# A change to a kernel

A Trainium2 kernel in raw Bass. Each change is traced through the code before it is run; then its result is given, and at the end why.

## The inputs

From the reference program:

~~~python
D_MODEL = 1024
BATCH = 1
SEQ = 512
DEPTH = 1
GRID_W = 64
CTX_LEN = 256
D_A = D_MODEL
HEAD_A = 64
H_A = D_A // HEAD_A
R_W = 64
R_A = 64
R_G = 128
SHIFT_W = 3
GN_EPS = 64e-5
D_B = D_MODEL
CHUNK = 128
G_B = 8
C_B = D_B // G_B
N_EXP = 16
CAP_FACTOR = 2
D_FF = 2 * D_MODEL
N_RWKV = 3 * D_A + 2 * R_W + 2 * R_A + R_G
N_IN = N_RWKV + 2 * D_B + 2 * D_MODEL
ALPHA = (2 * DEPTH) ** 0.25
BETA = (8 * DEPTH) ** -0.25
LN_EPS = 1e-5
_first_inputs = first_inputs
_narrow_inputs = first_inputs
DEPTH_2 = 2
N_EVEN = (DEPTH_2 + 1) // 2
N_ODD = DEPTH_2 // 2
EPS = 1e-6
DA_HEADS = 4
DA_HEAD_DIM = 64
DA_WIDTH = DA_HEADS * 2 * DA_HEAD_DIM
Q_BLOCK = 128
T5_BUCKETS = 32
T5_MAX_DIST = 128
LRU_WIDTH = D_MODEL // 2
LRU_BLOCKS = 8
LRU_BLOCK = LRU_WIDTH // LRU_BLOCKS
CONV_W = 4
CONV_PAD = (2, 1)
LRU_C = 8.0
EVEN_IN = 4 * DA_WIDTH + 2 * LRU_WIDTH
EVEN_MIX = DA_WIDTH + LRU_WIDTH
NA_HEADS = 16
NA_HEAD_DIM = 64
NA_WIDTH = NA_HEADS * NA_HEAD_DIM
NA_WIN_R = 8
NA_WIN_C = 16
def setup_inputs(seed=0):
    out = dict(first_inputs(seed))
    for name, value in second_inputs(seed + 1).items():
        if name != "x":
            out[name + "_2"] = value
    return out
def setup_inputs(seed=0):
    import zlib
    import numpy as np
    out = dict(_drawn_inputs(seed))
    spreads = {}
    factors = {'ada_b_2': 6.959,
     'norm_g_2': 8.0,
     'final_g_2': 8.519,
     't5_table_2': 8.0,
     'da_lam_2': 8.0,
     'da_subln_g_2': 8.0,
     'lru_conv_b_2': 8.0,
     'lru_w_a_2': 3.358,
     'lru_b_a_2': 47.69,
     'lru_b_x_2': 8.0,
     'na_rpb_2': 8.0}
    for name, (base, spread) in spreads.items():
        noise = np.random.default_rng([zlib.crc32(name.encode()), seed]).standard_normal(out[name].shape)
        drawn = base * np.exp(spread * noise) if base else spread * noise
        out[name] = __import__('jax').numpy.asarray(drawn.astype(out[name].dtype))
    for name, factor in factors.items():
        out[name] = (out[name] * factor).astype(out[name].dtype)
    return out
~~~

## The kernel

This version passes the check below. Parts that the changes do not touch are left out, as marked.

~~~python
from contextlib import ExitStack
import concourse.bass as bass
import numpy as np
from concourse import mybir
F32 = mybir.dt.float32
ALU = mybir.AluOpType
ACT = mybir.ActivationFunctionType
AX = mybir.AxisListType
P = 128
T, TC, D = 512, 256, 1024
TA = T + TC
KT = D // P
NX, NC_ = T // P, TC // P
NT = NX + NC_
HEAD = 64
# ... lines 16 to 19 left out
N_EXP, CAP, D_FF = 16, 64, 2048
class Steps:
    def __init__(self, eng, sem, base=0):
        self.eng, self.sem, self.base, self.n = eng, sem, base, 0
    def then(self, ins):
        self.n += 1
        return ins.then_inc(self.sem, 1)
    def settle(self):
        self.eng.wait_ge(self.sem, self.base + self.n)
    def last(self, ins):
        self.then(ins)
        self.settle()
class Core:
    def __init__(self, nc, A, stack):
        self.nc, self.A, self.stack = nc, A, stack
        self.bank = [stack.enter_context(nc.psum_tensor(f"bank{i}", [P, 512], F32)) for i in range(8)]
        self.ident = self.sb("ident", [P, P])
# ... lines 37 to 45 left out
    def hold(self, eng, name):
        eng.sem_inc(self.held[name], 1)
    def sb(self, name, shape, stack=None):
        return (stack or self.stack).enter_context(self.nc.sbuf_tensor(name, shape, F32))
    def sem(self, name):
        return self.nc.alloc_semaphore(name)
# ... lines 52 to 57 left out
def stage_constants(k):
    nc, A = k.nc, k.A
    zeroed, loaded, turned, copied = (k.sem("const_" + x) for x in "zeroed loaded turned copied".split())
# ... lines 61 to 112 left out
        self.used, self.row_moved, self.turned, self.added = (k.sem(f"{name}_{x}") for x in "used row_moved turned added".split())
# ... lines 114 to 152 left out
def stage_modulated_norm(k, hT):
    nc, A = k.nc, k.A
    RING = 4
    names = "c_in x_in pad_made c_silu sel_made stats std normed turned moved_x moved_c scaled".split()
    S = {n: k.sem("n1_" + n) for n in names}
    own_d, own_p = k.sem("n1_dve"), k.sem("n1_pool")
# ... lines 159 to 240 left out
    for dst, z, n in parts:
        own.then(dve.tensor_scalar(dst, z, w[1], None, ALU.mult))
    own.settle()
    for dst, z, n in parts:
        own.then(dve.scalar_tensor_tensor(dst[:, 1:n], z[:, 0:n - 1], w[0], dst[:, 1:n], ALU.mult, ALU.add))
    own.settle()
    for dst, z, n in parts:
# ... lines 248 to 251 left out
    loaded, mm, shift_done = (k.sem("lr_" + x) for x in "loaded mm shift_done".split())
# ... lines 253 to 296 left out
def scan_masks(k, s):
    nc = k.nc
    m = dict(
        cum=k.sb("m_cum", [P, 2, P], s),
        pair=k.sb("m_pair", [P, 2, P], s),
# ... lines 302 to 304 left out
    made = k.sem("mask_made")
# ... lines 306 to 344 left out
def stage_scan(k, hT, th, da, sg, ya, spare):
    nc, A = k.nc, k.A
    bank = k.bank
# ... lines 348 to 351 left out
    S = {n: k.sem("scan_" + n) for n in names}
    own_d, own_p = k.sem("scan_dve"), k.sem("scan_pool")
    OWN_D, OWN_P = 23, 13
    start_at_one(nc, S)
    with ExitStack() as s:
# ... lines 357 to 385 left out
        X = k.sb("X", [P, 2, 2, 2, P], s)
# ... lines 387 to 413 left out
        def _(sp):
# ... lines 415 to 429 left out
            def columns(j):
                for i in range(3):
                    load(wj[:, :, i, :], w_rkv[:, :, i, j, :], "w_loaded")
# ... lines 433 to 449 left out
        def _(pe):
# ... lines 451 to 526 left out
            half = [slice(0, HEAD), slice(HEAD, P)]
# ... lines 528 to 571 left out
            def project(j, piece):
                b, i, lo, n, o = GEMMS[piece // 2]
                if piece == 0:
                    pe.wait_ge(S["w_loaded"], 1 + (j + 1) * 48)
                    pe.wait_ge(S["sig_done"], 1 + j * 3 + 3)
                    pe.wait_ge(S["a_done"], 1 + j * 3 + 3)
                for c in range(4 * (piece % 2), 4 * (piece % 2) + 4):
                    last = mm(bank[b][:, o:o + n], wj[:, c, i, :], hT[:, c, lo:lo + n], start=(c == 0), stop=(c == KT - 1))
                if piece % 2:
                    last.then_inc(S["gemm"], 1)
# ... lines 582 to 785 left out
        def _(pool):
            tt = pool.tensor_tensor
# ... lines 788 to 814 left out
        def _(dve):
            tt, stt, ts = dve.tensor_tensor, dve.scalar_tensor_tensor, dve.tensor_scalar
# ... lines 817 to 841 left out
            with dve.Fori(0, KT) as j:
# ... lines 843 to 898 left out
                def mask(n, l):
# ... lines 900 to 931 left out
                        dve.tensor_copy(pm[:, i, 0, :], bank[4 + i][:, 0:P]).then_inc(S["p_done"], 1)
# ... lines 933 to 955 left out
def stage_merge(k, hT, ya, x1):
    nc, A = k.nc, k.A
    bank = k.bank
    RING = 3
# ... lines 960 to 974 left out
    S = {n: k.sem("mg_" + n) for n in names}
    w_loaded = [k.sem(f"mg_w{i}") for i in range(RING)]
    own_d = k.sem("mg_dve")
    with ExitStack() as s, nc.Block() as block:
# ... lines 979 to 1066 left out
        def _(act):
            for i, (kind, n, _) in enumerate(outs):
# ... lines 1069 to 1071 left out
                if kind == "v":
                    dst, fn = v[:, n % NX, n // NX * 512:n // NX * 512 + 512], ACT.Gelu
                elif kind == "u":
                    dst, fn = u[:, n, :], ACT.Gelu
                else:
                    dst, fn = gates[:, n, :], ACT.Sigmoid
# ... lines 1078 to 1142 left out
def norm_rows(dve, own, x, st, mv, rs, stats, std, n_std, center=True):
# ... lines 1144 to 1151 left out
EX_RING = 6
EX_CHUNKS = 4 * (D_FF // 512) + 2 * (D_FF // 512)
# ... lines 1154 to 1162 left out
def stage_route(k, x1, xn, aff, rank, sc2, ring, w_in):
    nc, A, bank = k.nc, k.A, k.bank
    names = "w_in stats std normed turned moved logits shifted e_done aff_done a_turned a_moved stored spread lt_made".split()
    S = {n: k.sem("rt_" + n) for n in names}
    own_d, own_p = k.sem("rt_dve"), k.sem("rt_pool")
    affinity = nc.dram_tensor("affinity_dram", [N_EXP, T], F32).ap()
    with ExitStack() as s, nc.Block() as block:
        w = k.sb("router_w", [P, KT, N_EXP], s)
        hT = k.sb("h2T", [P, KT, T], s)
# ... lines 1172 to 1175 left out
        top = k.sb("rt_top", [P, NX], s)
        total = k.sb("rt_total", [P, NX], s)
# ... lines 1178 to 1197 left out
        def _(act):
            act.wait_ge(S["stats"], NX + 1)
            act.activation(rs[:], mv[:, :, 1], ACT.Sqrt, bias=eps[:, 0:1]).then_inc(S["std"], 1)
            for j in range(0, KT, 2):
                act.wait_ge(S["turned"], j + 1)
                act.activation(hT[:, j, :], bank[j % 4][:], ACT.Identity, scale=sc2[:, j:j + 1],
                               bias=k.mod[:, 3 * KT + j, 0:1]).then_inc(S["moved"], 1)
# ... lines 1205 to 1213 left out
        def _(pe):
            for j in range(KT):
                if j >= 4:
                    pe.wait_ge(S["moved" if j % 2 == 0 else "normed"], (j // 2 - 1) if j % 2 == 0 else NX + j // 2 - 1)
# ... lines 1218 to 1221 left out
                last.then_inc(S["turned"], 1)
            pe.wait_ge(S["w_in"], 16)
            pe.wait_ge(S["moved"], KT // 2)
# ... lines 1225 to 1229 left out
            last.then_inc(S["logits"], 1)
# ... lines 1231 to 1236 left out
        def _(dve):
# ... lines 1238 to 1244 left out
            for j in range(1, KT, 2):
                dve.wait_ge(S["turned"], j + 1)
                dve.tensor_scalar(hT[:, j, :], bank[j % 4][:], sc2[:, j:j + 1], k.mod[:, 3 * KT + j, 0:1],
                                  ALU.mult, ALU.add).then_inc(S["normed"], 1)
            dve.wait_ge(S["logits"], 1)
            logits = bank[4][:, 0:NX * N_EXP].rearrange("p (n e) -> p n e", n=NX)
# ... lines 1251 to 1253 left out
            dve.wait_ge(S["e_done"], NX)
# ... lines 1255 to 1277 left out
def stage_experts(k, x1, xn, aff, rank, sc2, ring, w_in):
    nc, A, bank = k.nc, k.A, k.bank
    PAIRS, RING, CHUNKS, NF = N_EXP // 2, EX_RING, EX_CHUNKS, D_FF // 512
# ... lines 1281 to 1283 left out
    S = {n: k.sem("ex_" + n) for n in names}
    used = k.sem("ex_used")
    silu_done = k.sem("ex_silu_done")
    own_d = k.sem("ex_dve")
# ... lines 1288 to 1290 left out
    with ExitStack() as s, nc.Block() as block:
# ... lines 1292 to 1311 left out
        def _(sp):
# ... lines 1313 to 1325 left out
            sp.wait_ge(used, PAIRS * CHUNKS)
# ... lines 1327 to 1409 left out
        def _(act):
            with act.Fori(0, PAIRS) as q:
                for half in range(2):
                    act.wait_ge(S["gathered"], 1 + q * 2 + half + 1)
# ... lines 1414 to 1418 left out
                for f in range(NF):
                    act.wait_ge(used, q * CHUNKS + 4 * f + 2)
                    act.wait_ge(S["hid_made"], 1 + (q * NF + f - 1 if f else q * NF))
                    act.activation(sil[:, f % 2, :], bank[f % 2][:], ACT.Silu).then_inc(silu_done, 1)
                    if f:
                        act.wait_ge(S["hid_turned"], 1 + q * NF + f)
                        act.activation(hidT[:, 4 * f - 4:4 * f, :].rearrange("p a c -> p (a c)"), bank[4][:],
                                       ACT.Copy).then_inc(S["hidT_made"], 1)
                act.wait_ge(S["hid_turned"], 1 + q * NF + NF)
                act.activation(hidT[:, 4 * NF - 4:4 * NF, :].rearrange("p a c -> p (a c)"), bank[4][:],
                               ACT.Copy).then_inc(S["hidT_made"], 1)
                act.wait_ge(used, q * CHUNKS + CHUNKS)
                for h in range(2):
                    act.activation(y[:, 512 * h:512 * h + 512], bank[5 + h][:], ACT.Copy).then_inc(S["y_moved"], 1)
            act.wait_ge(S["stats"], 1 + NX + 1)
            act.activation(rs[:], mv[:, :, 1], ACT.Sqrt, bias=eps[:, 0:1]).then_inc(S["std"], 1)
        @block.vector
        def _(dve):
# ... lines 1437 to 1474 left out
            dve.wait_ge(S["added"], 1 + 8 * PAIRS)
# ... lines 1476 to 1492 left out
DA_HEADS, LRU_C, LAM_INIT = 4, 8.0, 0.8 - 0.6
# ... lines 1494 to 1499 left out
def stage_rms_mod(k, x, hT, layer):
    nc, bank = k.nc, k.bank
    base = 48 + 24 * layer
    S = {n: k.sem(f"rms{layer}_" + n) for n in "eps_made square std normed turned moved_d moved_a gain_made".split()}
    own_d = k.sem(f"rms{layer}_dve")
    with ExitStack() as s, nc.Block() as block:
# ... lines 1506 to 1510 left out
        def _(act):
            for n in range(NX):
                act.activation(xn[:, n, :], x[:, n, :], ACT.Square, accum_out=ss[:, n:n + 1]).then_inc(S["square"], 1)
            act.wait_ge(S["square"], NX)
            act.wait_ge(S["eps_made"], 1)
            act.activation(ss[:], ss[:], ACT.Sqrt, scale=1.0 / D, bias=eps[:, 0:1]).then_inc(S["std"], 1)
            act.wait_ge(S["gain_made"], 1)
            for j in range(0, KT, 2):
                act.wait_ge(S["turned"], j + 1)
                act.activation(hT[:, j, :], bank[j % 4][:], ACT.Identity, scale=gain[:, j:j + 1],
                               bias=k.mod[:, base + j, 2:3]).then_inc(S["moved_a"], 1)
        @block.tensor
        def _(pe):
            for j in range(KT):
# ... lines 1525 to 1530 left out
                last.then_inc(S["turned"], 1)
        @block.vector
        def _(dve):
# ... lines 1534 to 1542 left out
            for j in range(1, KT, 2):
                dve.wait_ge(S["turned"], j + 1)
                dve.tensor_scalar(hT[:, j, :], bank[j % 4][:], gain[:, j:j + 1], k.mod[:, base + j, 2:3],
                                  ALU.mult, ALU.add).then_inc(S["moved_d"], 1)
def stage_project_out(k, mixT, x, w_out, layer):
    nc, bank = k.nc, k.bank
    base = 48 + 24 * layer + 2 * KT
    S = {n: k.sem(f"po{layer}_" + n) for n in "w0_in w1_in diag_made row_mm row_moved made gated".split()}
    own_d = k.sem(f"po{layer}_dve")
    with ExitStack() as s, nc.Block() as block:
# ... lines 1553 to 1577 left out
        def _(dve):
            own = Steps(dve, own_d)
            for j in range(KT):
                dve.tensor_scalar(diag[:, j, :], k.ident[:], k.mod[:, base + j, 2:3], None, ALU.mult).then_inc(S["diag_made"], 1)
# ... lines 1582 to 1592 left out
def stage_even_mixer(k, hT, mixT):
    nc, A, bank = k.nc, k.A, k.bank
# ... lines 1595 to 1597 left out
    S = {n: k.sem("ev_" + n) for n in names}
    w_loaded = [k.sem(f"ev_w{i}") for i in range(6)]
    own_d, own_p = k.sem("ev_dve"), k.sem("ev_pool")
    OWN_D, OWN_P = 27, 3
# ... lines 1602 to 1606 left out
    with ExitStack() as s, nc.Block() as block:
# ... lines 1608 to 1610 left out
        bias = k.sb("t5_bias", [P, DA_HEADS, 7 * P], s)
# ... lines 1612 to 1624 left out
        kk = k.sb("ev_k", [P, T], s)
# ... lines 1626 to 1635 left out
        top = k.sb("ev_top", [P, 2, 2], s)
        total = k.sb("ev_total", [P, 2, 2], s)
# ... lines 1638 to 1644 left out
        def _(sp):
# ... lines 1646 to 1650 left out
            sp.dma_start(skew[:], bass.AP(bias_rows, 0, [[1, P], [2 * T, DA_HEADS], [1, 7 * P]])).then_inc(S["bias_in"], 16)
            sp.wait_ge(S["bd_zeroed"], 1 + 1)
            with sp.Fori(0, 4) as j:
                sp.wait_ge(S["proj"], 1 + j * 6)
# ... lines 1655 to 1694 left out
        def _(pe):
            mm = pe.matmul
            with pe.Fori(0, 4) as j:
                pe.wait_ge(S["gates_done"], 1 + j * 4)
                pe.wait_ge(S["scored"], 1 + j * 8)
                for i, c in enumerate((4, 5, 0, 1, 2, 3)):
# ... lines 1701 to 1708 left out
                    last.then_inc(S["proj"], 1)
# ... lines 1710 to 1716 left out
                def score(n):
                    if n == 0:
                        pe.wait_ge(S["qkv_moved"], 1 + j * 3 + 3)
                        pe.wait_ge(S["ga_moved"], 1 + j + 1)
                    else:
                        pe.wait_ge(S["scored"], 1 + j * 8 + 2 * max(n - 1, 0))
                    for m in range(2):
                        h = slice(HEAD * m, HEAD * m + HEAD)
                        mm(bank[2 + 2 * (n % 2) + m][:], q[h, n * P:n * P + P], kk[h, :], start=True, stop=True).then_inc(S["logits"], 1)
                def turn(n):
                    pe.wait_ge(S["attn_done"], 1 + j * 4 + n + 1)
                    if n == 0:
                        pe.wait_ge(S["gates_done"], 1 + j * 4 + 4)
                    else:
                        pe.wait_ge(S["attnT_moved"], 1 + j * 4 + n)
                    for c in range(NX):
                        last = pe.transpose(bank[6][:, c * P:c * P + P], attn[:, n % 2, c * P:c * P + P], k.ident[:])
                    last.then_inc(S["attn_turned"], 1)
                def values(n):
                    pe.wait_ge(S["attnT_moved"], 1 + j * 4 + n + 1)
                    for c in range(NX):
                        last = mm(bank[7][:, n * P:n * P + P], attnT[:, n % 2, c * P:c * P + P], v[:, c, :],
                                  start=(c == 0), stop=(c == NX - 1))
                    last.then_inc(S["pv"], 1)
# ... lines 1741 to 1752 left out
        def _(act):
            f = act.activation
            act.wait_ge(S["prep"], 1 + 1)
            f(lam2[:], lam2[:], ACT.Exp).then_inc(S["small_in"], 1)
            act.wait_ge(S["prep"], 1 + 2)
            f(sp_t[:, 1, :], sp_t[:, 0, :], ACT.Exp, scale=-1.0).then_inc(S["small_in"], 1)
            act.wait_ge(S["prep"], 1 + 3)
            f(sp_t[:, 3, :], sp_t[:, 2, :], ACT.Ln).then_inc(S["small_in"], 1)
            with act.Fori(0, 4) as j:
                act.wait_ge(S["proj"], 1 + j * 6 + 1)
                act.wait_ge(S["conv_done"], 1 + j)
                f(xp[:, 2:2 + T], bank[0][:], ACT.Copy).then_inc(S["xb_moved"], 1)
                act.wait_ge(S["proj"], 1 + j * 6 + 2)
                act.wait_ge(S["b_mixed"], 1 + j)
                f(gb[:], bank[1][:], ACT.Silu).then_inc(S["gb_moved"], 1)
                act.wait_ge(S["proj"], 1 + j * 6 + 6)
                act.wait_ge(S["a_mixed"], 1 + j)
                f(ga[:], bank[5][:], ACT.Silu).then_inc(S["ga_moved"], 1)
                act.wait_ge(S["u_done"], 1 + j)
                act.wait_ge(S["b_mixed"], 1 + j)
                for g, b in enumerate((0, 1, 6, 7)):
                    act.wait_ge(S["gate_mm"], 1 + j * 4 + g + 1)
                    f(gate[:, g, :], bank[b][:], ACT.Sigmoid, bias=cols[:, 5 + g:6 + g]).then_inc(S["gates_done"], 1)
                act.wait_ge(S["gates_done"], 1 + j * 4 + 4)
                for d in range(2):
                    f(a[:, d, :], gate[:, d, :], ACT.Exp, scale=cols[:, 9 + d:10 + d]).then_inc(S["a_done"], 1)
                for d in range(2):
                    f(th[:, d, :], gate[:, d, :], ACT.Tanh, scale=cposj[:, d:d + 1]).then_inc(S["tanh_done"], 1)
                def moved(n):
                    act.wait_ge(S["attn_turned"], 1 + j * 4 + n + 1)
                    act.wait_ge(S["pv"], 1 + j * 4 + max(n - 1, 0))
                    f(attnT[:, n % 2, :], bank[6][:], ACT.Copy).then_inc(S["attnT_moved"], 1)
                for n in range(NX):
                    act.wait_ge(S["top_done"], 1 + j * 4 + n + 1)
                    for m in range(2):
                        f(l[:, n % 2, m, :], l[:, n % 2, m, :], ACT.Exp, bias=top[:, n % 2, m:m + 1],
                          accum_out=total[:, n % 2, m:m + 1]).then_inc(S["e_done"], 1)
# ... lines 1790 to 1793 left out
                f(th[:], th[:], ACT.Sqrt, bias=tiny[:, 0:1]).then_inc(S["root_done"], 1)
                act.wait_ge(S["o_done"], 1 + j * 4)
                act.wait_ge(S["pv"], 1 + j * 4 + 4)
                for n in range(NX):
                    if n:
                        act.wait_ge(S["square"], 1 + j * 4 + n)
                    f(junk[:], bank[7][:, n * P:n * P + P], ACT.Square, accum_out=ss[:, n:n + 1]).then_inc(S["square"], 1)
                act.wait_ge(S["square"], 1 + j * 4 + 4)
                f(ss[:], ss[:], ACT.Sqrt, scale=1.0 / P, bias=eps[:, 0:1]).then_inc(S["std"], 1)
        @block.vector
        def _(dve):
            tt, stt, ts = dve.tensor_tensor, dve.scalar_tensor_tensor, dve.tensor_scalar
# ... lines 1806 to 1811 left out
            dve.tensor_reduce(lam2[:], lam4[:, 0:2, :], AX.X, ALU.add).then_inc(S["prep"], 1)
# ... lines 1813 to 1823 left out
            own.last(tt(sp_t[:, 3, :], sp_t[:, 3, :], sp_t[:, 0, :], ALU.add))
            own.last(ts(sp_t[:, 0, :], lam, -1.0, 0.0, ALU.mult, ALU.max))
            own.last(tt(sp_t[:, 3, :], sp_t[:, 3, :], sp_t[:, 0, :], ALU.add))
            own.then(ts(cneg[:, 0, :], sp_t[:, 3, :], -LRU_C, None, ALU.mult))
            own.then(ts(cneg[:, 1, :], sp_t[:, 3, :], LRU_C, None, ALU.mult))
            own.then(tt(neglam[:], lam2[:, 1:2], lam2[:, 0:1], ALU.subtract))
            own.settle()
            own.last(ts(neglam[:], neglam[:], LAM_INIT, None, ALU.subtract))
            dve.wait_ge(S["bias_in"], 1 + 16)
            for h in range(DA_HEADS):
                own.then(dve.tensor_copy(bias[:, h, :], skew[:, h, ::-1]))
            start = own.n
            with dve.Fori(0, 4) as j:
                own = Steps(dve, own_d, j * OWN_D + start)
# ... lines 1838 to 1844 left out
                dve.wait_ge(S["xb_moved"], 1 + j + 1)
                dve.wait_ge(S["u_done"], 1 + j)
                own.last(ts(xc[:], xp[:, 0:T], cols[:, 0:1], cols[:, 4:5], ALU.mult, ALU.add))
                own.last(stt(xc[:], xp[:, 1:1 + T], cols[:, 1:2], xc[:], ALU.mult, ALU.add))
                own.last(stt(xc[:], xp[:, 2:2 + T], cols[:, 2:3], xc[:], ALU.mult, ALU.add))
                stt(xc[:], xp[:, 3:3 + T], cols[:, 3:4], xc[:], ALU.mult, ALU.add).then_inc(S["conv_done"], 1)
                for i, dst in enumerate((q[:], kk[:], v[:].rearrange("p n c -> p (n c)"))):
                    dve.wait_ge(S["proj"], 1 + j * 6 + 3 + i)
                    dve.tensor_copy(dst, bank[2 + i][:]).then_inc(S["qkv_moved"], 1)
                def score(n):
                    view = bias[:, j, T - P - n * P:2 * T - P - n * P]
                    for m in range(2):
                        dve.wait_ge(S["logits"], 1 + j * 8 + 2 * n + m + 1)
                        stt(l[:, n % 2, m, :], bank[2 + 2 * (n % 2) + m][:], HEAD ** -0.5, view,
                            ALU.mult, ALU.add).then_inc(S["scored"], 1)
                    dve.wait_ge(S["scored"], 1 + j * 8 + 2 * n + 2)
                    own.last(dve.tensor_reduce(top[:, n % 2, :], l[:, n % 2], AX.X, ALU.max))
                    ts(top[:, n % 2, :], top[:, n % 2, :], -1.0, None, ALU.mult).then_inc(S["top_done"], 1)
                def weigh(n):
                    t = total[:, n % 2, :]
                    dve.wait_ge(S["e_done"], 1 + j * 8 + 2 * n + 2)
                    own.last(dve.reciprocal(t, t))
                    own.then(tt(t[:, 1:2], t[:, 1:2], neglam[:], ALU.mult))
                    if n >= 2:
                        dve.wait_ge(S["attn_turned"], 1 + j * 4 + n - 1)
                    own.last(ts(attn[:, n % 2, :], l[:, n % 2, 0, :], t[:, 0:1], None, ALU.mult))
                    stt(attn[:, n % 2, :], l[:, n % 2, 1, :], t[:, 1:2], attn[:, n % 2, :], ALU.mult, ALU.add).then_inc(S["attn_done"], 1)
                score(0)
                for n in range(NX):
                    if n + 1 < NX:
                        score(n + 1)
                    weigh(n)
                dve.wait_ge(S["std"], 1 + j + 1)
                dve.wait_ge(S["o_turned"], 1 + j)
                own.last(dve.reciprocal(ss[:], ss[:]))
                for n in range(NX):
                    ts(o[:, n, :], bank[7][:, n * P:n * P + P], ss[:, n:n + 1], None, ALU.mult).then_inc(S["o_done"], 1)
                dve.wait_ge(S["u_done"], 1 + j + 1)
                own.then(dve.tensor_tensor_scan(gate[:, 0, :], a[:, 0, :], u[:, 0, :], 0.0, ALU.mult, ALU.add))
                own.last(dve.tensor_tensor_scan(gate[:, 1, ::-1], a[:, 1, ::-1], u[:, 1, ::-1], 0.0, ALU.mult, ALU.add))
                own.last(tt(gate[:, 0, :], gate[:, 0, :], gate[:, 1, :], ALU.add))
                tt(mixT[:, DA_HEADS + j, :], gate[:, 0, :], gb[:], ALU.mult).then_inc(S["b_mixed"], 1)
                dve.wait_ge(S["o_turned"], 1 + j + 1)
                stt(mixT[:, j, :], bank[6][:], subln[:, 0:1], ga[:], ALU.mult, ALU.mult).then_inc(S["a_mixed"], 1)
                assert own.n == OWN_D, own.n
NA_HEADS, ROWS, COLS, WIN = 16, T // HEAD, HEAD, 16
# ... lines 1891 to 1900 stand in the diff
    table_dram = nc.dram_tensor("na_table_dram", [NA_HEADS, DR, 2 * COLS], F32)
    skewed = [bass.AP(table_dram, r * 2 * COLS, [[DR * 2 * COLS, NA_HEADS], [1, COLS], [2 * COLS, M], [1, COLS]]) for r in range(2)]
    w_in = A["odd_w_in_2"][0].rearrange("(i p) (s n c) -> n s p i c", p=P, s=4, n=PAIRS)
    start_at_one(nc, S)
    with ExitStack() as s, nc.Block() as block:
# ... lines 1906 to 1917 stand in the diff
        pT = k.sb("na_pT", [P, 2, 2, T], s)
        @block.sync
        def _(sp):
            sp.dma_start(rpb[:], A["na_rpb_2"][0].rearrange("h r c -> h (r c)")).then_inc(S["rpb_in"], 16)
# ... lines 1922 to 1935 stand in the diff
            pool.memset(table[:], 0.0).then_inc(S["zeroed"], 1)
            own.last(pool.memset(mask[:], 0.0))
            for r in range(2):
                rows = slice(HEAD * r, HEAD * r + HEAD)
                lo, hi = mask[rows, WIN:COLS], mask[rows, 0:COLS - WIN]
                own.last(pool.affine_select(out=lo, in_=lo, compare_op=ALU.is_ge, fill=NEVER, base=COLS - 1 - WIN + WIN // 2,
                                            pattern=[[-1, COLS - WIN]], channel_multiplier=-1))
# ... lines 1943 to 2025 stand in the diff
            dve.wait_ge(S["rpb_in"], 1 + 16)
# ... lines 2027 to 2070 stand in the diff
    own_d = k.sem("fin_dve")
    with ExitStack() as s, nc.Block() as block:
        gain = k.sb("final_gain", [P, D], s)
        sq = k.sb("fin_sq", [P, NX, D], s)
        ss = k.sb("fin_ss", [P, NX], s)
        eps = k.sb("fin_eps", [P, 1], s)
        @block.sync
        def _(sp):
            sp.dma_start(gain[:], A["final_g_2"].partition_broadcast(P)).then_inc(S["g_in"], 16)
            for n in range(NX):
                sp.wait_ge(S["done"], n + 1)
                sp.dma_start(out[0, n * P:n * P + P, :], x[:, n, :]).then_inc(S["stored"], 16)
            sp.wait_ge(S["stored"], 16 * NX)
        @block.scalar
        def _(act):
            for n in range(NX):
                act.activation(sq[:, n, :], x[:, n, :], ACT.Square, accum_out=ss[:, n:n + 1]).then_inc(S["square"], 1)
            act.wait_ge(S["square"], NX)
            act.wait_ge(S["eps_made"], 1)
            act.activation(ss[:], ss[:], ACT.Sqrt, scale=1.0 / D, bias=eps[:, 0:1]).then_inc(S["std"], 1)
        @block.vector
        def _(dve):
            own = Steps(dve, own_d)
            dve.memset(eps[:], RMS_EPS).then_inc(S["eps_made"], 1)
            dve.wait_ge(S["std"], 1)
            own.last(dve.reciprocal(ss[:], ss[:]))
            dve.wait_ge(S["g_in"], 16)
            for n in range(NX):
                dve.scalar_tensor_tensor(x[:, n, :], x[:, n, :], ss[:, n:n + 1], gain[:], ALU.mult, ALU.mult).then_inc(S["done"], 1)
def two_block_program(nc, A, out):
    with ExitStack() as stack:
        k = Core(nc, A, stack)
        x = k.sb("x1", [P, NX, D])
        stage_constants(k)
        with nc.cleanup_on_exit(), ExitStack() as mixer:
            hT = k.sb("hT", [P, KT, TA], mixer)
            ya = k.sb("ya", [P, KT, T], mixer)
            stage_modulated_norm(k, hT)
            with ExitStack() as scan:
                th = k.sb("th", [HEAD, 2, TA], scan)
                da = k.sb("da", [HEAD, 2, TA], scan)
                sg = k.sb("sg", [P, T], scan)
                stage_low_rank(k, hT, th, da, sg)
                stage_scan(k, hT, th, da, sg, ya, x)
            stage_merge(k, hT, ya, x)
        with nc.cleanup_on_exit(), ExitStack() as moe:
# ... lines 2117 to 2124 left out
        hT = k.sb("h2T_mixer", [P, KT, T])
        mixT = k.sb("mixT", [P, KT, T])
        stage_rms_mod(k, x, hT, 0)
        stage_even_mixer(k, hT, mixT)
        stage_project_out(k, mixT, x, A["even_w_out_2"][0], 0)
        stage_rms_mod(k, x, hT, 1)
        stage_odd_mixer(k, hT, mixT)
        stage_project_out(k, mixT, x, A["odd_w_out_2"][0], 1)
# ... lines 2133 to 2148 left out
~~~

## The check

Each version is built for the chip and then run in the instruction-level simulator with its race detector on. The run must end, and the outputs must be finite and agree with the reference within bounds. A version can fail by a data race, a semaphore race, a deadlock, NaN or inf, wrong values, a read of memory that it has not written, or a refusal by the build. The simulator fills memory that was never written with NaN and refuses most reads of bytes that still belong to an earlier tile.

## Change 1, to the kernel above

~~~diff
--- before.py
+++ after.py
@@ -1891,10 +1891,11 @@
 def stage_odd_mixer(k, hT, mixT):
     nc, A, bank = k.nc, k.A, k.bank
     PAIRS, M = NA_HEADS // 2, 2 * ROWS - 2
-    names = """rpb_in zeroed table_made table_stored mask_made bias_in bias_masked proj qk_moved v_moved g_moved
+    names = """rpb_in zeroed table_made table_stored mask_made bias_masked proj qk_moved v_moved g_moved
         logits scored top_done e_done p_done turned pT_moved pv mixed""".split()
     S = {n: k.sem("na_" + n) for n in names}
     w_loaded = [k.sem(f"na_w{i}") for i in range(4)]
+    bias_in = [k.sem(f"na_bias_in{p}") for p in range(2)]
     own_d, own_p = k.sem("na_dve"), k.sem("na_pool")
     OWN_D = 16
     DR, DC = 2 * ROWS - 1, 2 * WIN - 1
@@ -1906,12 +1907,12 @@
         rpb = k.sb("rpb", [NA_HEADS, DR * DC], s)
         table = k.sb("na_table", [NA_HEADS, DR, 2 * COLS], s)
         mask = k.sb("na_mask", [P, COLS], s)
-        bias = k.sb("na_bias", [P, 2, M, COLS], s)
+        bias = k.sb("na_bias", [P, 2, 2, M, COLS], s)
         w = k.sb("na_w", [P, 4, KT, P], s)
-        q = k.sb("na_q", [P, T], s)
-        kk = k.sb("na_k", [P, T], s)
-        v = k.sb("na_v", [P, NX, P], s)
-        g = k.sb("na_g", [P, T], s)
+        q = k.sb("na_q", [P, 2, T], s)
+        kk = k.sb("na_k", [P, 2, T], s)
+        v = k.sb("na_v", [P, 2, NX, P], s)
+        g = k.sb("na_g", [P, 2, T], s)
         l = k.sb("na_l", [P, 2, 2, T], s)
         top = k.sb("na_top", [P, 2, 2], s)
         total = k.sb("na_total", [P, 2, 2], s)
@@ -1922,14 +1923,26 @@
             sp.wait_ge(S["table_made"], 1 + 1)
             sp.dma_start(table_dram.ap(), table[:]).then_inc(S["table_stored"], 16)
             sp.wait_ge(S["table_stored"], 1 + 16)
-            with sp.Fori(0, PAIRS) as j:
+            def columns(j, turn):
                 for i in range(4):
-                    sp.wait_ge(S["proj"], 1 + j * 4)
+                    if i == 0:
+                        sp.wait_ge(S["proj"], 1 + turn * 4)
                     sp.dma_start(w[:, i], w_in[j, i]).then_inc(w_loaded[i], 16)
-                sp.wait_ge(S["scored"], 1 + j * 8)
+            def biases(j, p):
+                if not isinstance(j, int) or j:
+                    sp.wait_ge(S["scored"], 1 + (j - 1) * 8)
                 for h in range(2):
                     for r in range(2):
-                        sp.dma_start(bias[HEAD * r:HEAD * r + HEAD, h], skewed[r][j * 2 + h]).then_inc(S["bias_in"], 16)
+                        sp.dma_start(bias[HEAD * r:HEAD * r + HEAD, p, h], skewed[r][j * 2 + h]).then_inc(bias_in[p], 16)
+            columns(0, 0)
+            biases(0, 0)
+            with sp.Fori(0, PAIRS // 2 - 1) as i:
+                for p in (1, 0):
+                    columns(i * 2 + 2 - p, i * 2 + 2 - p)
+                    biases(i * 2 + 2 - p, p)
+            columns(PAIRS - 1, PAIRS - 1)
+            biases(PAIRS - 1, 1)
+            columns(0, PAIRS)
         @block.gpsimd
         def _(pool):
             own = Steps(pool, own_p)
@@ -1943,83 +1956,108 @@
                 own.last(pool.affine_select(out=hi, in_=hi, compare_op=ALU.is_ge, fill=NEVER, base=WIN // 2 - 1 - (COLS - 1),
                                             pattern=[[1, COLS - WIN]], channel_multiplier=1))
             pool.sem_inc(S["mask_made"], 1)
-            with pool.Fori(0, PAIRS) as j:
-                pool.wait_ge(S["bias_in"], 1 + j * 64 + 64)
-                pool.tensor_tensor(bias[:].rearrange("p h m c -> p (h m) c"), bias[:].rearrange("p h m c -> p (h m) c"),
-                                   mask[:].unsqueeze(1).to_broadcast([P, 2 * M, COLS]), ALU.add).then_inc(S["bias_masked"], 1)
+            with pool.Fori(0, PAIRS // 2) as i:
+                for p in range(2):
+                    pool.wait_ge(bias_in[p], i * 64 + 64)
+                    pair = bias[:, p].rearrange("p h m c -> p (h m) c")
+                    pool.tensor_tensor(pair, pair, mask[:].unsqueeze(1).to_broadcast([P, 2 * M, COLS]), ALU.add)\
+                        .then_inc(S["bias_masked"], 1)
         @block.tensor
         def _(pe):
             mm = pe.matmul
-            with pe.Fori(0, PAIRS) as j:
-                pe.wait_ge(S["scored"], 1 + j * 8)
-                for i in range(4):
+            def project(j, i, half):
+                o = bank[2 + i % 2]
+                if half == 0:
                     pe.wait_ge(w_loaded[i], j * 16 + 16)
-                    for t in range(KT):
-                        if i == 2:
-                            for n in range(NX):
-                                last = mm(bank[i][:, n * P:n * P + P], hT[:, t, n * P:n * P + P], w[:, i, t, :],
-                                          start=(t == 0 and n == 0), stop=(t == KT - 1), skip_group_check=True)
-                        else:
-                            last = mm(bank[i][:], w[:, i, t, :], hT[:, t, :], start=(t == 0), stop=(t == KT - 1))
+                    if i < 2:
+                        pe.wait_ge(S["v_moved" if i == 0 else "g_moved"], 1 + j)
+                    else:
+                        pe.wait_ge(S["qk_moved"], 1 + j * 2 + i - 1)
+                for t in range(4 * half, 4 * half + 4):
+                    if i == 2:
+                        for n in range(NX):
+                            last = mm(o[:, n * P:n * P + P], hT[:, t, n * P:n * P + P], w[:, i, t, :],
+                                      start=(t == 0 and n == 0), stop=(t == KT - 1), skip_group_check=True)
+                    else:
+                        last = mm(o[:], w[:, i, t, :], hT[:, t, :], start=(t == 0), stop=(t == KT - 1))
+                if half:
                     last.then_inc(S["proj"], 1)
-                def score(n):
-                    if n == 0:
-                        pe.wait_ge(S["qk_moved"], 1 + j * 2 + 2)
-                    elif n == 1:
-                        pe.wait_ge(S["g_moved"], 1 + j + 1)
-                        pe.wait_ge(S["v_moved"], 1 + j + 1)
-                    else:
-                        pe.wait_ge(S["scored"], 1 + j * 8 + 2 * n - 2)
+            def score(j, p, n):
+                if n == 0:
+                    pe.wait_ge(S["qk_moved"], 1 + j * 2 + 2)
+                pe.wait_ge(S["scored"], 1 + j * 8 + 2 * n)
+                for h in range(2):
+                    c = slice(HEAD * h, HEAD * h + HEAD)
+                    mm(bank[h][:], q[c, p, n * P:n * P + P], kk[c, p, :], start=True, stop=True).then_inc(S["logits"], 1)
+            def turn(j, n):
+                for h in range(2):
+                    pe.wait_ge(S["p_done"], 1 + j * 8 + 2 * n + h + 1)
+                    pe.wait_ge(S["pT_moved"], 1 + j * 8 + 2 * max(n - 1, 0) + (h + 1 if n else 0))
+                    for c in range(NX):
+                        last = pe.transpose(bank[4 + h][:, c * P:c * P + P], l[:, n % 2, h, c * P:c * P + P], k.ident[:])
+                    last.then_inc(S["turned"], 1)
+            def values(j, p, n):
+                pe.wait_ge(S["pT_moved"], 1 + j * 8 + 2 * n + 2)
+                pe.wait_ge(S["mixed"], 1 + j * 4 + max(n - 1, 0))
+                pe.wait_ge(S["v_moved"], 1 + j + 1)
+                k.hold(pe, "pe")
+                for c in range(NX):
                     for h in range(2):
-                        c = slice(HEAD * h, HEAD * h + HEAD)
-                        mm(bank[2 * (n % 2) + h][:], q[c, n * P:n * P + P], kk[c, :], start=True, stop=True).then_inc(S["logits"], 1)
-                def turn(n):
-                    for h in range(2):
-                        pe.wait_ge(S["p_done"], 1 + j * 8 + 2 * n + h + 1)
-                        pe.wait_ge(S["pT_moved"], 1 + (j * 8 + 2 * max(n - 1, 0) + (h + 1 if n else 0)))
-                        for c in range(NX):
-                            last = pe.transpose(bank[4 + h][:, c * P:c * P + P], l[:, n % 2, h, c * P:c * P + P], k.ident[:])
-                        last.then_inc(S["turned"], 1)
-                def values(n):
-                    pe.wait_ge(S["pT_moved"], 1 + j * 8 + 2 * n + 2)
-                    pe.wait_ge(S["mixed"], 1 + j * 4 + max(n - 1, 0))
-                    pe.wait_ge(S["v_moved"], 1 + j + 1)
-                    for c in range(NX):
-                        for h in range(2):
-                            e = slice(HEAD * h, HEAD * h + HEAD)
-                            last = mm(bank[6 + n % 2][e, 0:P], v[:, c, e], pT[:, n % 2, h, c * P:c * P + P],
-                                      start=(c == 0), stop=(c == NX - 1), skip_group_check=True)
-                    last.then_inc(S["pv"], 1)
-                score(0)
-                score(1)
-                for n in range(NX):
-                    turn(n)
-                    if n + 2 < NX:
-                        score(n + 2)
-                    values(n)
+                        e = slice(HEAD * h, HEAD * h + HEAD)
+                        last = mm(bank[6 + n % 2][e, 0:P], v[:, p, c, e], pT[:, n % 2, h, c * P:c * P + P],
+                                  start=(c == 0), stop=(c == NX - 1), skip_group_check=True)
+                last.then_inc(S["pv"], 1)
+            for i in range(4):
+                for half in range(2):
+                    project(0, i, half)
+            with pe.Fori(0, PAIRS // 2) as i:
+                for p in range(2):
+                    j = i * 2 + p
+                    score(j, p, 0)
+                    for n in range(NX):
+                        project(j + 1, n, 0)
+                        if n:
+                            values(j, p, n - 1)
+                        project(j + 1, n, 1)
+                        if n + 1 < NX:
+                            score(j, p, n + 1)
+                        turn(j, n)
+                    values(j, p, NX - 1)
         @block.scalar
         def _(act):
             f = act.activation
-            with act.Fori(0, PAIRS) as j:
+            def move_v(j, p):
                 act.wait_ge(S["proj"], 1 + j * 4 + 3)
-                act.wait_ge(S["pv"], 1 + j * 4)
-                f(v[:].rearrange("p n c -> p (n c)"), bank[2][:], ACT.Copy).then_inc(S["v_moved"], 1)
+                f(v[:, p].rearrange("p n c -> p (n c)"), bank[2][:], ACT.Copy).then_inc(S["v_moved"], 1)
+            def move_g(j, p):
                 act.wait_ge(S["proj"], 1 + j * 4 + 4)
-                act.wait_ge(S["mixed"], 1 + j * 4)
-                f(g[:], bank[3][:], ACT.Silu).then_inc(S["g_moved"], 1)
-                def moved(n):
-                    for h in range(2):
-                        act.wait_ge(S["turned"], 1 + j * 8 + 2 * n + h + 1)
-                        act.wait_ge(S["pv"], 1 + j * 4 + max(n - 1, 0))
-                        f(pT[:, n % 2, h, :], bank[4 + h][:], ACT.Copy).then_inc(S["pT_moved"], 1)
-                for n in range(NX):
-                    for h in range(2):
-                        act.wait_ge(S["top_done"], 1 + j * 8 + 2 * n + h + 1)
-                        f(l[:, n % 2, h, :], l[:, n % 2, h, :], ACT.Exp, bias=top[:, n % 2, h:h + 1],
-                          accum_out=total[:, n % 2, h:h + 1]).then_inc(S["e_done"], 1)
-                    if n:
-                        moved(n - 1)
-                moved(NX - 1)
+                f(g[:, p], bank[3][:], ACT.Silu).then_inc(S["g_moved"], 1)
+            def weigh(j, n):
+                for h in range(2):
+                    act.wait_ge(S["top_done"], 1 + j * 8 + 2 * n + h + 1)
+                    f(l[:, n % 2, h, :], l[:, n % 2, h, :], ACT.Exp, bias=top[:, n % 2, h:h + 1],
+                      accum_out=total[:, n % 2, h:h + 1]).then_inc(S["e_done"], 1)
+            def moved(j, n):
+                for h in range(2):
+                    act.wait_ge(S["turned"], 1 + j * 8 + 2 * n + h + 1)
+                    act.wait_ge(S["pv"], 1 + j * 4 + max(n - 1, 0))
+                    f(pT[:, n % 2, h, :], bank[4 + h][:], ACT.Copy).then_inc(S["pT_moved"], 1)
+            move_v(0, 0)
+            move_g(0, 0)
+            with act.Fori(0, PAIRS // 2) as i:
+                for p in range(2):
+                    j = i * 2 + p
+                    weigh(j, 0)
+                    for n in range(NX):
+                        if n == 3:
+                            act.wait_ge(S["mixed"], 1 + j * 4)
+                            move_g(j + 1, 1 - p)
+                        if n == 2:
+                            act.wait_ge(S["pv"], 1 + j * 4)
+                            move_v(j + 1, 1 - p)
+                        if n + 1 < NX:
+                            weigh(j, n + 1)
+                        moved(j, n)
         @block.vector
         def _(dve):
             tt, stt, ts = dve.tensor_tensor, dve.scalar_tensor_tensor, dve.tensor_scalar
@@ -2027,44 +2065,47 @@
             dve.wait_ge(S["zeroed"], 1 + 1)
             dve.tensor_copy(table[:, :, COLS - WIN:COLS + WIN - 1], rpb[:, ::-1].rearrange("h (r c) -> h r c", c=DC)).then_inc(S["table_made"], 1)
             dve.wait_ge(S["mask_made"], 1 + 1)
-            with dve.Fori(0, PAIRS) as j:
-                own = Steps(dve, own_d, j * OWN_D)
-                for i, dst in enumerate((q, kk)):
-                    dve.wait_ge(S["proj"], 1 + j * 4 + 1 + i)
-                    dve.wait_ge(S["logits"], 1 + j * 8)
-                    dve.tensor_copy(dst[:], bank[i][:]).then_inc(S["qk_moved"], 1)
-                dve.wait_ge(S["bias_masked"], 1 + j + 1)
-                def score(n):
-                    for h in range(2):
-                        dve.wait_ge(S["logits"], 1 + j * 8 + 2 * n + h + 1)
-                        if n >= 2:
-                            dve.wait_ge(S["turned"], 1 + j * 8 + 2 * (n - 2) + h + 1)
-                        else:
-                            dve.wait_ge(S["turned"], 1 + j * 8)
-                        flat = bias[:, h].rearrange("p m c -> p (m c)")[:, P * n:P * n + T][:, ::-1]
-                        stt(l[:, n % 2, h, :], bank[2 * (n % 2) + h][:], HEAD ** -0.5, flat, ALU.mult, ALU.add).then_inc(S["scored"], 1)
-                        dve.wait_ge(S["scored"], 1 + j * 8 + 2 * n + h + 1)
-                        own.last(dve.tensor_reduce(top[:, n % 2, h:h + 1], l[:, n % 2, h, :], AX.X, ALU.max))
-                        ts(top[:, n % 2, h:h + 1], top[:, n % 2, h:h + 1], -1.0, None, ALU.mult).then_inc(S["top_done"], 1)
-                def normal(n):
-                    for h in range(2):
-                        t = total[:, n % 2, h:h + 1]
-                        dve.wait_ge(S["e_done"], 1 + j * 8 + 2 * n + h + 1)
-                        own.last(dve.reciprocal(t, t))
-                        ts(l[:, n % 2, h, :], l[:, n % 2, h, :], t, None, ALU.mult).then_inc(S["p_done"], 1)
-                def mix(n):
-                    dve.wait_ge(S["pv"], 1 + j * 4 + n + 1)
-                    dve.wait_ge(S["g_moved"], 1 + j + 1)
-                    tt(mixT[:, j, n * P:n * P + P], bank[6 + n % 2][:, 0:P], g[:, n * P:n * P + P], ALU.mult).then_inc(S["mixed"], 1)
-                score(0)
-                for n in range(NX):
-                    if n + 1 < NX:
-                        score(n + 1)
-                    normal(n)
-                    if n:
-                        mix(n - 1)
-                mix(NX - 1)
-                assert own.n == OWN_D, own.n
+            def move_qk(j, p, i):
+                dve.wait_ge(S["proj"], 1 + j * 4 + 1 + i)
+                dve.tensor_copy((q, kk)[i][:, p], bank[2 + i][:]).then_inc(S["qk_moved"], 1)
+            def score(own, j, p, n):
+                for h in range(2):
+                    dve.wait_ge(S["logits"], 1 + j * 8 + 2 * n + h + 1)
+                    dve.wait_ge(S["turned"], 1 + j * 8 + (2 * (n - 2) + h + 1 if n >= 2 else 0))
+                    flat = bias[:, p, h].rearrange("p m c -> p (m c)")[:, P * n:P * n + T][:, ::-1]
+                    stt(l[:, n % 2, h, :], bank[h][:], HEAD ** -0.5, flat, ALU.mult, ALU.add).then_inc(S["scored"], 1)
+                    dve.wait_ge(S["scored"], 1 + j * 8 + 2 * n + h + 1)
+                    own.last(dve.tensor_reduce(top[:, n % 2, h:h + 1], l[:, n % 2, h, :], AX.X, ALU.max))
+                    ts(top[:, n % 2, h:h + 1], top[:, n % 2, h:h + 1], -1.0, None, ALU.mult).then_inc(S["top_done"], 1)
+            def normal(own, j, n):
+                for h in range(2):
+                    t = total[:, n % 2, h:h + 1]
+                    dve.wait_ge(S["e_done"], 1 + j * 8 + 2 * n + h + 1)
+                    own.last(dve.reciprocal(t, t))
+                    ts(l[:, n % 2, h, :], l[:, n % 2, h, :], t, None, ALU.mult).then_inc(S["p_done"], 1)
+            def mix(j, p, n):
+                dve.wait_ge(S["pv"], 1 + j * 4 + n + 1)
+                dve.wait_ge(S["g_moved"], 1 + j + 1)
+                tt(mixT[:, j, n * P:n * P + P], bank[6 + n % 2][:, 0:P], g[:, p, n * P:n * P + P], ALU.mult).then_inc(S["mixed"], 1)
+            for i in range(2):
+                move_qk(0, 0, i)
+            with dve.Fori(0, PAIRS // 2) as i:
+                for p in range(2):
+                    j = i * 2 + p
+                    own = Steps(dve, own_d, j * OWN_D)
+                    dve.wait_ge(S["bias_masked"], 1 + j + 1)
+                    score(own, j, p, 0)
+                    normal(own, j, 0)
+                    for n in range(NX):
+                        if n:
+                            mix(j, p, n - 1)
+                        if n < 2:
+                            move_qk(j + 1, 1 - p, n)
+                        if n + 1 < NX:
+                            score(own, j, p, n + 1)
+                            normal(own, j, n + 1)
+                    mix(j, p, NX - 1)
+                    assert own.n == OWN_D, own.n
 def stage_final(k, x, out):
     nc, A = k.nc, k.A
     S = {n: k.sem("fin_" + n) for n in "g_in eps_made square std scaled done stored".split()}
~~~

### Trace

1. Hunks in order.
 - Names: `bias_in` leaves `S` and becomes a list of two semaphores.
 - Buffers: `bias`, `q`, `kk`, `v` and `g` gain a pair slot `p`.
 - Sync: `columns` and `biases` run one pair ahead, with an extra `columns(0, PAIRS)`.
 - Pool: masks slot `p` after `bias_in[p]`.
 - PE: `project(j+1, ...)` in halves on banks 2/3, scores on banks 0/1, turns on 4/5, values on 6/7, and a new `k.hold(pe, "pe")`.
 - Scalar: `move_v`/`move_g` for the next pair fall inside the current one.
 - Vector: `move_qk(j+1)` likewise, and `normal` follows `score` directly.

2. Bases. `start_at_one(nc, S)` gives members of `S` their leading 1. `bias_in` is now outside `S`, and the wait `pool.wait_ge(bias_in[p], i * 64 + 64)` has no 1. Four DMAs of 16 make 64 per use of a slot. Slot 0 serves pairs 0, 2, 4, 6 and slot 1 serves 1, 3, 5, 7, so the last wait is 256 = 4·64. Counts agree.

3. Can partial completions of two loads meet one `bias_in[p]` wait? The DMA page warns that only the full count means landed. The next load into slot `p`, pair j, waits `scored >= 1 + (j-1)*8`, meaning every score of pair j-2 is finished. Those scores wait `bias_masked`, which follows the Pool wait for the full 64. So the four DMAs of one fill are alone on the semaphore. The same wait protects slot `p` from being overwritten while DVE reads it. For j=1 it is 1, trivially met, and slot 1 is fresh. For j=7 it is 49, pairs 0 to 5.

4. `w`: only i == 0 waits, `proj >= 1 + turn*4`. Is `w[:, 3]` still being read when reloaded? All four projections of pair turn-1 have incremented `proj` by then, each on its last matmul. That covers i=3. Loads: one before the loop, two on each of three trips, pair 7, and the extra, nine in all. PE's last wait is `8*16+16` = 144 = 9·16. The extra load reads `w_in[0]`, in bounds.

5. Banks 2/3 in `project(j, i, half)`. Order in bank 2: q(j), v(j), q(j+1). Writing q(j) waits `v_moved >= 1 + j`, so v of 0..j-1 is out; v(j) waits `qk_moved >= 1 + 2j + 1`, so q(j) is out. Bank 3: k(j) waits `g_moved >= 1 + j`; g(j) waits `qk_moved >= 1 + 2j + 2`. For j=0 the first waits are 1 and met, and the v wait is 2, given by the DVE prologue. Neither DVE nor ACT reads a bank while PE writes it.

6. Does interleaving break accumulation? Between the halves stands `values`, which writes banks 6/7. The PSUM page says `first_mm` clears bits only in its own bank and quadrants, so the half sum in bank 2 or 3 keeps its bits. For v, only `(t == 0 and n == 0)` starts; the other three column ranges find cleared bits and overwrite. Half 1 begins at t=4, so no second start occurs.

7. Banks 0/1: PE waits `scored >= 1 + j*8 + 2*n`, both heads of n-1. At j=1, n=0 that is 9, all of pair 0. DVE reads only after `logits`. Closed by that wait.

8. Slots of `q`/`kk`: `move_qk(j+1, 1-p, n)` overwrites what pair j-1 scored. It has no wait on `logits` of its own. However DVE passed `logits >= 1 + (j-1)*8 + 8` in the score of pair j-1, n=3, h=1, earlier on its own queue. Readers are done. PE's score of pair j+1 waits `qk_moved >= 1 + (j+1)*2 + 2`.

9. Slots of `v` and `g`: ACT waits `pv >= 1 + j*4` before `move_v(j+1, 1-p)`, so every `values` of pair j-1 is finished. `mixed >= 1 + j*4` precedes `move_g`, so every `mix` of j-1 has read `g[:, 1-p]`. `values` waits `v_moved >= 1 + j + 1`, and `mix` waits `g_moved >= 1 + j + 1`. Both hold.

10. `l`, `top`, `total`, `pT`: the score of n waits `turned` for n-2, and for n<2 all turns of earlier pairs, which orders PE's reads of `l`. `turned` follows `p_done`, which follows `e_done`, so `top` and `total` are free as well. `moved(n)` waits `pv >= 1 + j*4 + max(n-1, 0)`: n=1 needs the previous pair's last values, n=2 needs values(0), n=3 values(1). Right for two slots.

11. Can the engines lock? A middle pair, by dependency.
 - PE issues score 0, both halves of q(j+1), score 1 (after `scored` 2), then turn 0 (after normal 0).
 - DVE does score 0, normal 0 (ACT weigh 0), move q, score 1, normal 1; ACT does weigh 1 and moved 0 after turn 0.
 - PE n=1: first half of k, values 0 (after moved 0), second half, score 2, turn 1. DVE mix 0, move k, score 2, normal 2; ACT weigh 2, moved 1.
 - PE n=2: v half waits for q moved, values 1, second half, score 3, turn 2. ACT's `move_v` waits for that second half, whose predecessor values 1 needs moved 1, already issued by ACT. Then weigh 3, moved 2.
 - PE n=3: g half waits for k moved, values 2 needs moved 2, second half, turn 3. ACT `move_g`, moved 3. PE values 3.
 No cycle. Score 3 does not wait for `move_v`, and `weigh(j, 3)` only waits for score 3.

12. Sync against this: `columns(2)` waits `proj >= 9`, given within pair 0. `biases(2)` waits `scored >= 9`, also pair 0. Then `columns(3)` waits 13, given in pair 1, and its load is needed in pair 2. `biases(3)` waits 17, after pair 1. No load that an earlier pair needs stands behind such a wait. The last, `columns(0, 8)`, waits 33, given in pair 6, and serves pair 7.

13. Tail: in pair 7, `project(8)` takes `proj` to 37, as `move_g(8)` wants (1+32+4). The dummy q, k, v, g go to slot 0 and are never used; pair 6's reads are closed by steps 8 and 9. `mixT` is indexed by j at most 7.

14. Values: `mix` for n=0 and 1 in PSUM waits: `values(0)` and `values(1)` wait all old mixes, n=2 waits mix 0, n=3 mix 1. DVE `own` makes 4·2 steps in `score` and 4·2 in `normal`, 16 = `OWN_D`. The head slices and the reversed bias view are unchanged apart from `p`.

15. `k.hold(pe, "pe")` only increments `self.held["pe"]`; the definition of `held` is in left-out lines, so whether the key exists is not visible. Operands stay legal: Pool touches only SBUF, and matmuls write one bank each. SBUF grows by 7168 + 8192 bytes to about 73 KB in this stage, beside `x1`, `h2T_mixer` and `mixT` at 16 KB each, far below the limit.

16. Weighing: no fault found. The riskiest new access is the vector copy into `q[:, 1-p]` during pair j, closed by DVE's earlier `dve.wait_ge(S["logits"], 1 + j * 8 + 2 * n + h + 1)` in the previous pair. Residual doubt rests on the unseen `held` table. The forecast is a pass.

Verdict before the run: it passes the check (chance of passing: 88 in 100).

### Result

The version passed the check.

## Why change 1 passed

A near version failed with a semaphore race:

~~~text
SemaphoreRace: SP (I-6687) increments semaphore 183:na_bias_in from 65 to 81 and is not ordered after Pool (I-6812)'s wait for it >= 65, which can be met by SP (I-6638) (incremented it to 17), SP (I-6639) (incremented it to 33), SP (I-6640) (incremented it to 49), SP (I-6641) (incremented it to 65) and also by SP (I-6639) (incremented it to 33), SP (I-6640) (incremented it to 49), SP (I-6641) (incremented it to 65) and this update: on hardware the wait may pass after either.
~~~

From that version to this one:

~~~diff
--- before.py
+++ after.py
@@ -1892,8 +1892,9 @@
     nc, A, bank = k.nc, k.A, k.bank
     PAIRS, M = NA_HEADS // 2, 2 * ROWS - 2
-    names = """rpb_in zeroed table_made table_stored mask_made bias_in bias_masked proj qk_moved v_moved g_moved
+    names = """rpb_in zeroed table_made table_stored mask_made bias_masked proj qk_moved v_moved g_moved
         logits scored top_done e_done p_done turned pT_moved pv mixed""".split()
     S = {n: k.sem("na_" + n) for n in names}
     w_loaded = [k.sem(f"na_w{i}") for i in range(4)]
+    bias_in = [k.sem(f"na_bias_in{p}") for p in range(2)]
     own_d, own_p = k.sem("na_dve"), k.sem("na_pool")
     OWN_D = 16
@@ -1933,5 +1934,5 @@
                 for h in range(2):
                     for r in range(2):
-                        sp.dma_start(bias[HEAD * r:HEAD * r + HEAD, p, h], skewed[r][j * 2 + h]).then_inc(S["bias_in"], 16)
+                        sp.dma_start(bias[HEAD * r:HEAD * r + HEAD, p, h], skewed[r][j * 2 + h]).then_inc(bias_in[p], 16)
             columns(0, 0)
             biases(0, 0)
@@ -1958,5 +1959,5 @@
             with pool.Fori(0, PAIRS // 2) as i:
                 for p in range(2):
-                    pool.wait_ge(S["bias_in"], 1 + (i * 2 + p) * 64 + 64)
+                    pool.wait_ge(bias_in[p], i * 64 + 64)
                     pair = bias[:, p].rearrange("p h m c -> p (h m) c")
                     pool.tensor_tensor(pair, pair, mask[:].unsqueeze(1).to_broadcast([P, 2 * M, COLS]), ALU.add)\
~~~

The easiest place to break is the pair-ahead bias load. `biases(1, 1)` waits only for `scored >= 1`, which is met from the start. The `columns(1, 1)` before it waits for `proj >= 5`, which PE's prologue gives without Pool's bias wait (DVE's part of it needs only Pool's earlier `mask_made`). So pair 1's four DMAs may run while Pool still waits for pair 0's.

The near version counts both pairs on `S["bias_in"]`. Pool's first wait there is 1 + 64 = 65. The message names I-6638 to I-6641, which take the count to 65, and I-6687, which adds 16 and can stand in for I-6638. The wait may then pass with part of pair 0's bias missing. That I-6687 belongs to pair 1 follows from the code. The DMA page of the Trainium skill gives the rule: one semaphore per in-flight slot, because a later DMA's early completions can fill the count of an earlier wait.

Here `.then_inc(bias_in[p], 16)` and `pool.wait_ge(bias_in[p], i * 64 + 64)` split the count by slot. The next fill of a slot, pair j, waits for `scored >= 1 + (j - 1) * 8`. That covers the scores of pair j-2, which follow `bias_masked` and so Pool's wait on that slot.

The trace in hindsight. The forecast was right. Step 3 decided it: it asked whether a later load could help meet a `bias_in[p]` wait, and closed that through `scored` and `bias_masked`; for j=7 the recount gives 1 + 6·8 = 49, pairs 0 to 5. Step 2's 256 = 4·64 and step 13's 37 = 1 + 9·4 also recount. Step 15 left the `held` key open, since its lines are left out; the pass shows that the call builds and runs. The pass also bears out, in the simulator, step 11's finding of no cycle. Behaviour on a chip: not run.

To carry over. When loads are moved a turn ahead into two slots, check for each DMA wait whether the next turn's increments are ordered neither after that wait nor after the increments it counts; if so, give each slot its own semaphore, with its refill ordered after the wait or after the increments that the wait counts.
